# A change to a kernel

A Trainium2 kernel in Tile for eight cores. Each change is traced through the code before it is run; then its result is given, and at the end why.

## The inputs

From the reference program:

~~~python
D_MODEL = 2048
BATCH = 1
SEQ = 256
DEPTH = 1
CTX_LEN = 256
GRID_W = 64
SSM_EXPAND = 2
D_INNER = SSM_EXPAND * D_MODEL
SSM_HEAD_DIM = 64
SSM_HEADS = D_INNER // SSM_HEAD_DIM
SSM_GROUPS = 8
HEADS_PER_GROUP = SSM_HEADS // SSM_GROUPS
SSM_STATE = 128
SSM_CONV = 5
CHUNK = 128
CONV_DIM = D_INNER + 2 * SSM_GROUPS * SSM_STATE
D_CF = D_MODEL
CF_KERNEL = 31
D_FF = -(-8 * D_MODEL // (3 * 256)) * 256
EPS = 1e-6
OFF_Z = D_INNER
OFF_XBC = OFF_Z + CONV_DIM
OFF_DT = OFF_XBC + 2 * SSM_HEADS
OFF_GLU = OFF_DT + 2 * D_CF
D_IN_TOTAL = OFF_GLU + 2 * D_MODEL
kernel_name = "hybrid_ssd_conformer_dit_block"
_first_inputs = setup_float32
_narrow_inputs = setup_float32
~~~

The reference program's inputs, by name, type and shape, before any split over the cores:

~~~text
x: bfloat16 [1, 256, 2048]
c: bfloat16 [1, 2048]
ctx: bfloat16 [1, 256, 2048]
c_ctx: bfloat16 [2048]
w_mod: bfloat16 [1, 2048, 12288]
b_mod: bfloat16 [1, 12288]
norm_mix: bfloat16 [1, 2048]
w_in: bfloat16 [1, 2048, 18560]
ssm_conv_w: bfloat16 [1, 5, 6144]
ssm_conv_b: bfloat16 [1, 6144]
dt_bias: bfloat16 [1, 2, 64]
a_log: bfloat16 [1, 2, 64]
d_skip: bfloat16 [1, 64]
ssm_norm: bfloat16 [1, 4096]
cf_conv_w: bfloat16 [1, 31, 2048]
cf_conv_b: bfloat16 [1, 2048]
cf_ln_g: bfloat16 [1, 2048]
cf_ln_b: bfloat16 [1, 2048]
w_proj_a: bfloat16 [1, 4096, 2048]
w_proj_b: bfloat16 [1, 2048, 2048]
w_out: bfloat16 [1, 2048, 2048]
norm_ffn: bfloat16 [1, 2048]
w_ffn_gate: bfloat16 [1, 2048, 5632]
w_ffn_up: bfloat16 [1, 2048, 5632]
w_ffn_down: bfloat16 [1, 5632, 2048]
norm_final: bfloat16 [2048]
~~~

## The kernel

This version passes the check below. Parts that the changes do not touch are left out, as marked.

~~~python
from concourse import mybir, bass
import contextlib
AX = ("core_a", "core_b", "hbm")
def input_shard_spec():
    col = (None, None, AX)
    return {
        "w_proj_a": col, "w_proj_b": col, "w_out": col,
        "w_ffn_gate": col, "w_ffn_up": col, "w_ffn_down": col,
        "ssm_norm": (None, AX), "d_skip": (None, AX),
        "dt_bias": col, "a_log": col, "cf_conv_w": col,
        "cf_conv_b": (None, AX), "cf_ln_g": (None, AX), "cf_ln_b": (None, AX),
        "norm_ffn": (None, AX), "norm_final": (AX,),
    }
def kernel(tc, ins, outs):
    nc = tc.nc
    bf = mybir.dt.bfloat16
    f32 = mybir.dt.float32
    A = mybir.AluOpType
    F = mybir.ActivationFunctionType
    X = mybir.AxisListType.X
    G = [list(range(8))]
    ds = bass.ds
    V, S, PE, GP, SP = nc.vector, nc.scalar, nc.tensor, nc.gpsimd, nc.sync
    EPS = 1e-6
    with contextlib.ExitStack() as es:
# ... lines 26 to 28 left out
        psum = es.enter_context(tc.psum_pool(name="ps", bufs=1))
        E = mybir.EngineType
        es.enter_context(tc.manual_schedule(engines={E.PE, E.DVE, E.Activation, E.Pool, E.SP}))
        def big(name):
            return psum.tile([128, 512], f32, name=name, tag="big", bufs=6)
        def small(shape, dt, name):
            return psum.tile(shape, dt, name=name, tag="small", bufs=2)
        def wt(shape, name):
            return wpool.tile(shape, bf, name=name, tag="w", bufs=8)
        def at_(shape, dt, name, tag, bufs):
            return apool.tile(shape, dt, name=name, tag=tag, bufs=bufs)
        def L8(shape, name, dt=bf):
            return at_(shape, dt, name, "L8", 5)
        def J4(shape, name, dt=bf):
            return at_(shape, dt, name, "J4", 4)
        def T2(shape, name, dt=f32):
            return at_(shape, dt, name, "T2", 4)
        def T1(shape, name, dt=f32):
# ... lines 47 to 68 stand in the diff
        def ld(out, in_):
            n = out.shape[1]
            if n < 2:
                ld1(out, in_)
                return
            ld1(out[:, 0:n // 2], in_[:, 0:n // 2])
            ld1(out[:, n // 2:n], in_[:, n // 2:n])
        pr2 = ct([52, 128], bf, "pr2")
        alg = ct([128, 16], bf, "alg")
        S.dma_start(out=pr2[0:16], in_=ins["c"][0].rearrange("(k p) -> k p", p=128))
        S.dma_start(out=pr2[16:32], in_=ins["c_ctx"][:].rearrange("(k p) -> k p", p=128))
        S.dma_start(out=pr2[32:48], in_=ins["norm_mix"][0].rearrange("(k p) -> k p", p=128))
        S.dma_start(out=pr2[48:52], in_=ins["ssm_norm"][0].rearrange("(k p) -> k p", p=128))
        ctx_v = ins["ctx"][0].rearrange("(t p) d -> p t d", p=128)
        x_v = ins["x"][0].rearrange("(t p) d -> p t d", p=128)
        rawc = wt([128, 2, 2048], "rawc")
        ld(rawc[:, 0:1], ctx_v[:, 0:1])
        ld(rawc[:, 1:2], ctx_v[:, 1:2])
        pid = nc.sync.partition_id()
        w_mod = ins["w_mod"][0].rearrange("(k p) (s c) -> p k s c", p=128, s=6)
        wm0 = [wt([128, 16, 256], "wm0%d" % s) for s in range(2)]
        def ldm(s, q):
            ld1(wm0[s][:, 8 * q:8 * q + 8], w_mod[:, 8 * q:8 * q + 8, s, ds(pid * 256, 256)])
        ldm(1, 0)
        pcf = ct([11, 256], bf, "pcf")
        pbm = ct([6, 256], bf, "pbm")
        SP.dma_start(out=pbm[:], in_=ins["b_mod"][0].rearrange("(s d) -> s d", s=6)[:, ds(pid * 256, 256)])
        ldm(1, 1)
        cw = ct([6, 768], bf, "cw")
        dtb = ct([128, 16], bf, "dtb")
        dsk = ct([128, 8], bf, "dsk")
# ... lines 100 to 108 stand in the diff
        for q in range(2):
            ld(wbc[:, 8 * q:8 * q + 8, 0:128], w_in[:, 8 * q:8 * q + 8, ds(8192 + pid * 128, 128)])
        rawx = wt([128, 2, 2048], "rawx")
        for t in range(2):
            ld(rawx[:, t:t + 1], x_v[:, t:t + 1])
        wdt = ct([128, 16, 16], bf, "wdt")
        ld(wdt[:, :, 0:8], w_in[:, :, ds(10240 + pid * 8, 8)])
        ld(wdt[:, :, 8:16], w_in[:, :, ds(10304 + pid * 8, 8)])
        for q in range(2):
            ld(wbc[:, 8 * q:8 * q + 8, 128:256], w_in[:, 8 * q:8 * q + 8, ds(9216 + pid * 128, 128)])
# ... lines 119 to 132 left out
        def loadk(name, src, nk=16):
# ... lines 134 to 152 left out
        for u, (k0, n) in enumerate(KS):
            w = wt([128, n, 1408], "wgu%d" % u)
            ld(w[:, :, 0:704], gv[:, k0:k0 + n])
            ld(w[:, :, 704:1408], uv[:, k0:k0 + n])
            wgu.append(w)
            for k in range(k0, k0 + n):
                kmap[k] = (u, k - k0)
        dn_v = ins["w_ffn_down"][0].rearrange("(r k) c -> k r c", r=8)
        wdn = []
        for j in range(3):
            w = wt([128, 2, 8, 256], "wdn%d" % j)
            for i in range(2):
                b = (2 * j + i) * 128
                m = min(128, 704 - b)
                ld(w[0:m, i], dn_v[b:b + m])
            wdn.append(w)
        ident = ct([128, 128], bf, "ident")
        V.memset(ident[:], 0.0)
        GP.affine_select(out=ident[:], in_=ident[:], compare_op=A.not_equal, fill=1.0, base=0, pattern=[[-1, 128]], channel_multiplier=1)
        ones = ct([128, 128], bf, "ones")
        V.memset(ones[:], 1.0)
        onesf = ct([128, 128], f32, "onesf")
        V.memset(onesf[:], 1.0)
        identf = ct([128, 128], f32, "identf")
        mhalf = ct([128, 4], f32, "mhalf")
        V.memset(mhalf[:], -0.5)
        V.tensor_copy(identf[:], ident[:])
        at = [ct([128, 6, 128], bf, "at%d" % c) for c in range(2)]
        for c in range(2):
            V.memset(at[c][64:128, 5], 0.0)
        pidg = nc.gpsimd.partition_id()
        for (o, n, src) in ((0, 512, pidg * 512), (512, 128, 4096 + pidg * 128), (640, 128, 5120 + pidg * 128)):
            GP.dma_start(out=cw[0:5, o:o + n], in_=ins["ssm_conv_w"][0, :, ds(src, n)])
            GP.dma_start(out=cw[5:6, o:o + n], in_=ins["ssm_conv_b"][:, ds(src, n)])
        def tri(name, mult, step, op):
            t = ct([128, 128], bf, name)
            GP.affine_select(out=t[:], in_=ones[:], compare_op=op, fill=0.0, base=0, pattern=[[step, 128]], channel_multiplier=mult)
            return t
        def rsqrt(out, ssum, n):
            V.tensor_scalar(out, ssum, 1.0 / n, EPS, A.mult, A.add)
            GP.tensor_tensor(out, out, mhalf[:, 0:out.shape[1]], A.pow)
        ss = ct([128, 2, 2, 2], f32, "ss")
        rr = ct([128, 2, 2], f32, "rr")
        def square(raw, t, s, eng, lo, hi, col):
            junk = J4([128, 2048], "junk")
            o = ss[:, s, t, col:col + 1]
            if eng is S:
# ... lines 200 to 210 stand in the diff
            for _ in range(n):
                PE.matmul(pw[:], ones[:], ones[:], start=True, stop=True)
        sc = ct([128, 16, 2], bf, "sc")
        pt2p = small([128, 52], bf, "pt2p")
        pt2 = ct([128, 52], f32, "pt2")
        PE.transpose(pt2p[:], pr2[:], ident[0:52, 0:52])
        square(rawc, 0, 0, V, 0, 1024, 0)
        V.tensor_copy(pt2[:], pt2p[:])
        S.activation(sc[:].rearrange("p k v -> p v k"), pt2[:, 0:32].rearrange("p (v k) -> p v k", v=2), F.Silu)
        hTc = L8([128, 16, 256], "hTc")
        mps = small([128, 2, 2, 2], f32, "mps")
        def mod_mm(s):
            for j in range(2):
                for k in range(16):
                    PE.matmul(mps[:, s, j], wm0[s][:, k, j * 128:(j + 1) * 128], sc[:, k],
                              start=(s == 1 and j == 0 and k == 0), stop=(s == 0 and j == 1 and k == 15))
        def norm_half(raw, s, t, m=1024, v=True):
            if v:
                square(raw, t, s, V, 0, m, 0)
            square(raw, t, s, S, m, 2048, 1)
            V.tensor_tensor(rr[:, s, t:t + 1], ss[:, s, t, 0:1], ss[:, s, t, 1:2], A.add)
            rsqrt(rr[:, s, t:t + 1], rr[:, s, t:t + 1], 2048)
            V.tensor_scalar(raw[:, t], raw[:, t], rr[:, s, t:t + 1], None, A.mult)
        norm_half(rawc, 0, 0, v=False)
        norm_half(rawc, 0, 1)
        GP.dma_start(out=pcf[0:7], in_=ins["cf_conv_w"][0, 12:19, :])
        for i, nm in enumerate(("cf_conv_b", "cf_ln_g", "cf_ln_b", "norm_ffn")):
            GP.dma_start(out=pcf[7 + i:8 + i], in_=ins[nm][:, :])
        LE = tri("LE", -1, 1, A.is_ge)
        GE = tri("GE", 1, -1, A.is_ge)
        GT = tri("GT", 1, -1, A.is_gt)
        LT = tri("LT", -1, 1, A.is_gt)
        GP.dma_start(out=dtb[:], in_=ins["dt_bias"][0].rearrange("a b -> (a b)").partition_broadcast(128))
        GP.dma_start(out=alg[:], in_=ins["a_log"][0].rearrange("a b -> (a b)").partition_broadcast(128))
# ... lines 245 to 252 stand in the diff
            else:
                S.copy(hTc[:, 4 * b:4 * b + 4], tp[:])
        pbmp = small([128, 2, 6], bf, "pbmp")
        for j in range(2):
            PE.transpose(pbmp[:, j], pbm[:, j * 128:(j + 1) * 128], ident[0:6, 0:6])
# ... lines 258 to 267 stand in the diff
        for i in range(6):
            PE.transpose(cwp[:, i], cw[:, i * 128:(i + 1) * 128], ident[0:6, 0:6])
        pcfp = small([128, 2, 12], bf, "pcfp")
        for j in range(2):
            PE.transpose(pcfp[:, j, 0:11], pcf[:, j * 128:(j + 1) * 128], ident[0:11, 0:11])
        warm(14)
        V.tensor_copy(cwt[:], cwp[:])
        cdiag = L8([128, 6, 5, 128], "cdiag")
        pad = L8([128, 6, 2, 260], "pad")
        V.memset(pad[:, :, :, 0:2], 0.0)
        V.memset(pad[:, :, :, 258:260], 0.0)
        Ac = ct([128, 2, 16], f32, "Ac")
# ... lines 280 to 293 stand in the diff
        V.tensor_copy(pct[:, :, 0:11], pcfp[:, :, 0:11])
        fdiag = ct([128, 2, 7, 128], bf, "fdiag")
        xbcT = L8([128, 6, 512], "xbcT")
        xtok = [at_([128, 2, 512], bf, "xtok%d" % s, "X2", 2) for s in range(2)]
        btok = ct([128, 4, 128], bf, "btok")
        def project_xs(s, hT):
            ps = [big("pxs") for _ in range(2)]
            for k in range(16):
# ... lines 302 to 313 stand in the diff
            for i in range(n):
                for k in range(16):
                    PE.matmul(pb[:, i * 256:i * 256 + 256], wbc[:, k, i * 128:(i + 1) * 128], hT[:, k], start=(k == 0), stop=(k == 15))
            (S.copy if s == 0 else V.tensor_copy)(pad[:, 4:4 + n, s, 2:258], pb[:, 0:n * 256].rearrange("p (i t) -> p i t", i=n))
        pdt = small([128, 4, 16], f32, "pdt")
# ... lines 319 to 322 left out
        def conv(s, pairs=(0, 2, 4)):
            sl = slice(s * 256, s * 256 + 256)
            nt = 5 if s == 0 else 6
            for i0 in pairs:
                pc = big("pc")
                for i in range(i0, min(nt, i0 + 2)):
                    o = pc[:, (i - i0) * 256:(i - i0) * 256 + 256]
                    for k in range(5):
                        PE.matmul(o, cdiag[:, i, k], pad[:, i, s, k:k + 256], start=(k == 0), stop=(k == 4))
                for i in range(i0, min(nt, i0 + 2)):
                    S.activation(xbcT[:, i, sl], pc[:, (i - i0) * 256:(i - i0) * 256 + 256], F.Silu, bias=cwt[:, i, 5:6])
        def to_tokens(s):
            bp = small([128, 2, 128], bf, "bp")
            for c in range(2):
                PE.transpose(bp[:, c], xbcT[:, 4, (2 * s + c) * 128:(2 * s + c + 1) * 128], ident[:])
            xp = [psum.tile([128, 4, 128], bf, name="xp", tag="big", bufs=6) for _ in range(2)]
            for c in range(2):
                for i in range(4):
                    PE.transpose(xp[c][:, i], xbcT[:, i, (2 * s + c) * 128:(2 * s + c + 1) * 128], ident[:])
# ... lines 342 to 353 stand in the diff
        conv(0, (0,))
# ... lines 355 to 361 stand in the diff
        to_tokens(0)
        an = ct([128, 16], f32, "an")
        dtr = ct([128, 4, 16], f32, "dtr")
        V.tensor_tensor(dtr[:], pdt[:], dtb[:].unsqueeze(1).to_broadcast([128, 4, 16]), A.add)
        dtt = ct([128, 4, 16], f32, "dtt")
        S.activation(dtt[:], dtr[:], F.Softplus)
        S.activation(an[:], alg[:], F.Exp)
        dab = ct([128, 4, 16], bf, "dab")
        V.scalar_tensor_tensor(dab[:], dtt[:], -1.0, an[:].unsqueeze(1).to_broadcast([128, 4, 16]), A.mult, A.mult)
        rdas = {}
        for c, d in ((0, 0), (0, 1), (1, 0), (1, 1)):
            trim = LE if d == 0 else GE
            rda = T2([128, 8, 128], "rda", bf)
            (V if d == 0 else GP).tensor_tensor(
# ... lines 376 to 423 left out
        for d in range(2):
            ps = big("pst")
# ... lines 426 to 499 left out
        def z_chunk(c):
# ... lines 501 to 503 left out
            S.activation(sz[:, c], pz[:], F.Silu)
        gss = ct([128, 2], f32, "gss")
        def g_chunk(c, py):
            g = T1([128, 512], "g", bf)
            V.tensor_tensor(g[:], py[:], sz[:, c], A.mult)
            junk2 = T1([128, 512], "junk2", bf)
            S.activation(junk2[:], g[:], F.Square, accum_out=gss[:, c:c + 1])
            return g
        def g_T(c, g):
            gp = small([128, 4, 128], bf, "gp")
            for i in range(4):
                PE.transpose(gp[:, i], g[:, i * 128:(i + 1) * 128], ident[:])
            gT = ct([128, 514], bf, "gT%d" % c)
            V.tensor_tensor(gT[:, 0:512].rearrange("p (i t) -> p i t", i=4), gp[:], pt2[:, 48:52].unsqueeze(2).to_broadcast([128, 4, 128]), A.mult)
# ... lines 518 to 527 stand in the diff
            o = pcv[:, j * 256:(j + 1) * 256]
            for n, k in enumerate([3, 2, 4, 1, 5, 0, 6]):
                sh = (k - 3) * 64
                a, b = max(0, -sh), min(256, 256 - sh)
                PE.matmul(o[:, a:b], fdiag[:, j, k], glu[:, j, a + sh:b + sh], start=(n == 0), stop=(n == 6))
        for j in range(2):
            o = pcv[:, j * 256:(j + 1) * 256]
            V.tensor_scalar(cv[:, 0, j], o, pct[:, j, 7:8], None, A.add)
            S.activation(cv[:, 1, j], o, F.Square, bias=pct[:, j, 7:8])
# ... lines 537 to 539 left out
        z_chunk(0)
        pst = small([128, 2, 2], f32, "pstat")
        for c in range(2):
            for q in range(2):
                for j in range(2):
# ... lines 545 to 552 stand in the diff
        xd[1, 1] = scaled("xd11", 3, dtt[:, 3, 8:16], V)
        masks(1)
        tg = at_([128, 4, 256], bf, "tg", "X2", 2)
        pgs = {}
        def gates(q, i):
            if i == 0:
                pgs[q] = big("pg")
            pg = pgs[q]
            for k in range(16):
                PE.matmul(pg[:, i * 256:(i + 1) * 256], wga[k // 8][:, k % 8, (2 * q + i) * 128:(2 * q + i + 1) * 128], hTx[:, k], start=(k == 0), stop=(k == 15))
            if i == 1:
                S.activation(fl(tg[:, 2 * q:2 * q + 2]), pg[:], F.Tanh, scale=0.5)
        py0 = y_chunk(0, yos0)
        lsum = ct([128, 4], f32, "lsum")
        V.tensor_reduce(lsum[:], lall[:].rearrange("p r c -> p c r"), X, A.add)
# ... lines 568 to 570 left out
        m2 = ct([128, 2], f32, "m2")
        V.tensor_tensor(m2[:], mr[:, 0], mr[:, 0], A.mult)
        V.scalar_tensor_tensor(mr[:, 1], lv[:, :, 1], 1.0 / 2048, m2[:], A.mult, A.subtract)
        V.tensor_scalar(mr[:, 1], mr[:, 1], 0.0, EPS, A.max, A.add)
        GP.tensor_tensor(mr[:, 1], mr[:, 1], mhalf[:, 0:2], A.pow)
# ... lines 576 to 581 stand in the diff
                dg = T1([128, 128], "dg")
                V.tensor_scalar(dg[:], identf[:], mr[:, q, cc_:cc_ + 1], None, A.mult)
                PE.matmul(pln[:, (2 * q + cc_) * 128:(2 * q + cc_ + 1) * 128], onesf[:], dg[:], start=True, stop=True)
        cfT = ct([128, 2, 256], bf, "cfT")
        V.tensor_tensor(cv[:, 0], cv[:, 0], pln[:, 0:256].unsqueeze(1).to_broadcast([128, 2, 256]), A.subtract)
        V.tensor_tensor(cv[:, 0], cv[:, 0], pln[:, 256:512].unsqueeze(1).to_broadcast([128, 2, 256]), A.mult)
# ... lines 588 to 602 stand in the diff
                PE.transpose(pxr[:, j, c * 128:(c + 1) * 128], xres[:, c, j * 128:(j + 1) * 128], ident[:])
        xrT = ct([128, 2, 256], bf, "xrT")
        V.tensor_copy(xrT[:], pxr[:])
        gb = ct([128, 256], f32, "gb")
        g2d = []
        for j in range(2):
            dg = at_([128, 128], f32, "g2d", "g2d", 2)
            V.tensor_scalar(dg[:], identf[:], mo[:, 3, j:j + 1], None, A.mult)
            g2d.append(dg)
        def g2_rows():
            pgb = small([128, 256], f32, "pgb")
            for j in range(2):
                PE.matmul(pgb[:, j * 128:(j + 1) * 128], onesf[:], g2d[j][:], start=True, stop=True)
            S.copy(gb[:], pgb[:])
# ... lines 617 to 623 left out
        def proj(c):
            tk = slice(c * 128, (c + 1) * 128)
            pyb = big("pyb")
            for j in range(2):
                for k in range(16):
                    PE.matmul(pyb[:, j * 128:(j + 1) * 128], wpb[:, k, j * 128:(j + 1) * 128], cfe[:, k // 2, k % 2, tk], start=(k == 0), stop=(k == 15))
            dg = row_scale(ge[c][:, :, 512:514], 4096, "rg%d" % c)
            prg = small([128, 128], f32, "prg")
            PE.matmul(prg[:], onesf[:], dg[:], start=True, stop=True)
            tga = T1([128, 2, 128], "tga")
            rgs = T1([128, 128], "rgs")
            S.copy(rgs[:], prg[:])
            V.scalar_tensor_tensor(tga[:], tg[:, 0:2, tk], 1.0, rgs[:].unsqueeze(1).to_broadcast([128, 2, 128]), A.add, A.mult)
            mb = T1([128, 2, 128], "mb")
            V.scalar_tensor_tensor(mb[:], tg[:, 2:4, tk], 1.0, pyb[:, 0:256].rearrange("p (j t) -> p j t", j=2), A.add, A.mult)
            pya = big("pya")
            for j in range(2):
                for k in range(32):
                    PE.matmul(pya[:, j * 128:(j + 1) * 128], wpa[k // 16][:, k % 16, j * 128:(j + 1) * 128], ge[c][:, k // 4, (k % 4) * 128:(k % 4) * 128 + 128], start=(k == 0), stop=(k == 31))
            ma = T1([128, 2, 128], "ma")
# ... lines 644 to 657 stand in the diff
            for j in range(2):
                for k in range(16):
                    PE.matmul(po[:, j * 128:(j + 1) * 128], wo[:, k, j * 128:(j + 1) * 128], mev[c][:, k // 2, k % 2], start=(k == 0), stop=(k == 15))
            for j in range(2):
                V.scalar_tensor_tensor(x1T[c][:, j], po[:, j * 128:(j + 1) * 128], g1h[:, j:j + 1], xrT[:, j, tk], A.mult, A.add)
            sq = T1([128, 2, 128], "sq")
            S.activation(sq[:], x1T[c][:], F.Square)
            pay = ct([128, 260], bf, "hpay%d" % c)
            for j in range(2):
                V.tensor_scalar(pay[:, j * 129:j * 129 + 128], x1T[c][:, j], a2[:, j:j + 1], None, A.mult)
            V.tensor_copy(pay[:, 0:258].rearrange("p (j t) -> p j t", j=2)[:, :, 128], mo[:, 1])
            if c == 0:
                g2_rows()
            pxs_ = small([128, 1], f32, "pxss")
            for j in range(2):
# ... lines 673 to 685 stand in the diff
            for c in range(2):
                px1 = small([128, 256], f32, "px1")
                for j in range(2):
                    PE.transpose(px1[:, j * 128:(j + 1) * 128], x1T[c][:, j], identf[:])
                S.copy(x1[:, c], px1[:])
# ... lines 691 to 696 stand in the diff
            prb = small([128, 128], f32, "prb")
            PE.matmul(prb[:], onesf[:], dg[:], start=True, stop=True)
            S.copy(rbs[c][:], prb[:])
# ... lines 700 to 707 stand in the diff
                    for k in range(16):
                        u, kk = kmap[k]
                        lhs = wgu[u][:, kk, q * 704 + ft * 128:q * 704 + ft * 128 + 128] if ft < 5 else wtl[k // 8][:, k % 8]
                        PE.matmul(pgu[:, q * 256:q * 256 + w_], lhs, hev[c][:, k // 2, (k % 2) * 129:(k % 2) * 129 + w_], start=(k == 0), stop=(k == 15))
                if c == 0 and ft in (0, 2):
                    rows(ft // 2)
                pv = pgu[:].rearrange("p (q t) -> p q t", q=2)
                if ft < 5:
                    if c == 0:
                        V.tensor_copy(fbias[:, ft], pv[:, :, 128])
                    sg_ = T1([128, 2, 128], "sg_")
                    V.tensor_tensor(sg_[:], pv[:, :, 0:128], rb[:].unsqueeze(1).to_broadcast([128, 2, 128]), A.mult)
                    sl = T1([128, 128], "sl")
                    S.activation(sl[:], sg_[:, 0], F.Silu, bias=fbias[:, ft, 0:1])
                    V.scalar_tensor_tensor(at[c][:, ft], sg_[:, 1], fbias[:, ft, 1:2], sl[:], A.add, A.mult)
                else:
                    if c == 0:
                        V.tensor_copy(fbias[:, 5, 0:1], pv[:, 0, 128:129])
                    sg_ = T1([128, 128], "sg5")
                    V.tensor_tensor(sg_[:], pv[:, 0, 0:128], rb[:], A.mult)
                    sl = T1([64, 128], "sl5")
                    S.activation(sl[:], sg_[0:64], F.Silu, bias=fbias[0:64, 5, 0:1])
                    up = T1([64, 128], "up5")
                    V.tensor_scalar(up[:], sg_[64:128], fbias[64:128, 5, 0:1], None, A.add)
                    V.tensor_tensor(at[c][0:64, 5], up[:], sl[:], A.mult)
                if c == 0 and ft in (1, 2):
                    for u in range(3 * (ft - 1), 3 * ft):
                        k0, n = KS[u]
                        for k in range(k0, k0 + n):
# ... lines 737 to 771 stand in the diff
~~~

## The check

Each version is built for the chip and then run in the instruction-level simulator with its race detector on. The run must end, and the outputs must be finite and agree with the reference within bounds. A version can fail by a data race, a semaphore race, a deadlock, NaN or inf, wrong values, a read of memory that it has not written, or a refusal by the build. The simulator fills memory that was never written with NaN and refuses most reads of bytes that still belong to an earlier tile. Tile gives a tile its slot at its first write; tiles of one tag take their slots in the order in which the code first writes them, while other ready work may be reordered; a deadlock over slots is found when the kernel is built.

## Change 1, to the kernel above

~~~diff
--- before.py
+++ after.py
@@ -47,22 +47,31 @@
             return at_(shape, dt, name, "T1", 6)
         def ct(shape, dt, name):
             return cpool.tile(shape, dt, name=name)
-        streams = [0]
-        def gather(every, mine, pat="R p f -> S p R f"):
-            streams[0] += 1
-            with tc.collective(replica_groups=G, shared_outs=[every], sems=1, stream="s%d" % (streams[0] % 8)) as cc:
-                inc = cc.remote_dma_broadcast_einops(every, mine, remote_sem=cc.sems[0], repeat=pat)
-                cc.wait_inc(cc.sems[0], inc, acquire=[every])
+        class Exchange:
+            count = 0
+            def __init__(self, *every):
+                Exchange.count += 1
+                self.every = list(every)
+                self.block = tc.collective(replica_groups=G, shared_outs=self.every, sems=len(every), stream="s%d" % (Exchange.count % 4))
+                self.cc = self.block.__enter__()
+                self.n = 0
+            def send(self, mine):
+                cc, e, sem = self.cc, self.every[self.n], self.cc.sems[self.n]
+                inc = cc.remote_dma_broadcast_einops(e, mine, remote_sem=sem, repeat="R p f -> S p R f")
+                cc.wait_inc(sem, inc, acquire=[e])
+                self.n += 1
+                if self.n == len(self.every):
+                    self.block.__exit__(None, None, None)
         def fl(ap):
             return ap.rearrange("p a b -> p (a b)")
+        mall = ct([128, 8, 8], f32, "mall")
+        xmod = Exchange(mall[:])
         dummy = ct([1, 16, 4], bf, "dummy")
         hist = []
         DEPTH = 4
         def ld1(out, in_):
             n = len(hist)
-            if n == 9:
-                SP.dma_start(out=dummy[:, 0:1], in_=hist[5])
-            elif n > 9 and n % 2 == 0:
+            if n > 11 and n % 2 == 0:
                 SP.dma_start(out=dummy[:, n // 2 % 16:n // 2 % 16 + 1], in_=hist[n - DEPTH])
             SP.dma_start(out=out, in_=in_)
             hist.append(out[0:1, 0:1, 0:4])
@@ -100,9 +109,13 @@
         nfin = ct([128, 256], bf, "nfin")
         ldm(0, 0)
         ldm(0, 1)
+        msrc = ct([128, 2, 2, 2], f32, "msrc")
         w_in = ins["w_in"][0].rearrange("(k p) c -> p k c", p=128)
         wxs = [wt([128, 8, 512], "wxs%d" % q) for q in range(2)]
         for q in range(2):
+            if q == 1:
+                hold = ct([1, 8], f32, "hold")
+                SP.dma_start(out=hold[:], in_=msrc[0:1].rearrange("p s j v -> p (s j v)"))
             for hh in range(2):
                 ld(wxs[q][:, 4 * hh:4 * hh + 4], w_in[:, q * 8 + 4 * hh:q * 8 + 4 * hh + 4, ds(4096 + pid * 512, 512)])
         wbc = wt([128, 16, 256], "wbc")
@@ -200,11 +213,13 @@
                 S.activation(junk[:, lo:hi], raw[:, t, lo:hi], F.Square, accum_out=o)
             else:
                 V.scalar_tensor_tensor(junk[:, lo:hi], raw[:, t, lo:hi], 1.0, raw[:, t, lo:hi], A.mult, A.mult, accum_out=o)
-        def transpose_in(raw):
+        def transpose_in(raw, between=None):
             r = [psum.tile([128, 4, 256], bf, name="tp", tag="big", bufs=6) for _ in range(4)]
             for t in range(2):
                 for k in range(16):
                     PE.transpose(r[k // 4][:, k % 4, t * 128:(t + 1) * 128], raw[:, t, k * 128:(k + 1) * 128], ident[:])
+                if t == 0 and between:
+                    between()
             return r
         def warm(n):
             pw = small([128, 128], f32, "pw")
@@ -245,8 +260,7 @@
         GP.dma_start(out=dsk[:], in_=ins["d_skip"][0].partition_broadcast(128))
         GP.dma_start(out=nfin[:], in_=ins["norm_final"][:].partition_broadcast(128))
         warm(60)
-        tps = transpose_in(rawc)
-        mod_mm(1)
+        tps = transpose_in(rawc, lambda: mod_mm(1))
         for b, tp in enumerate(tps):
             if b % 2 == 0:
                 V.tensor_copy(hTc[:, 4 * b:4 * b + 4], tp[:])
@@ -258,10 +272,10 @@
         mod_mm(0)
         pct = ct([128, 2, 18], f32, "pct")
         V.tensor_copy(pct[:, :, 11:17], pbmp[:])
-        msrc = ct([128, 2, 2, 2], f32, "msrc")
         V.tensor_tensor(msrc[:], mps[:], pct[:, :, 11:13].rearrange("p j s -> p s j").unsqueeze(3).to_broadcast([128, 2, 2, 2]), A.add)
-        mall = ct([128, 8, 8], f32, "mall")
-        gather(mall[:], msrc[:].rearrange("p s j v -> p (s j v)"))
+        xmod.send(msrc[:].rearrange("p s j v -> p (s j v)"))
+        lall = ct([128, 8, 4], f32, "lall")
+        xln = Exchange(lall[:])
         mav = mall[:].rearrange("p r (s j v) -> p r s j v", s=2, j=2)
         cwt = ct([128, 6, 6], f32, "cwt")
         cwp = small([128, 6, 6], bf, "cwp")
@@ -280,14 +294,14 @@
         for v in (1, 0):
             V.scalar_tensor_tensor(Ac[:, v].rearrange("p (r j) -> p r j", j=2), mav[:, :, 1, :, v], 1.0,
                                    pt2[:, 32:48].rearrange("p (r j) -> p r j", j=2), A.add, A.mult)
-        def modulate(out, src, k, v):
+        def modulate(out, src, k, v, eng):
             a_, b_ = Ac[:, v, k:k + 1], mav[:, k // 2, 0, k % 2, v:v + 1]
-            if k % 3 < 2:
+            if eng is V:
                 V.tensor_scalar(out, src, a_, b_, A.mult, A.add)
             else:
                 S.activation(out, src, F.Identity, scale=a_, bias=b_)
         for k in range(16):
-            modulate(hTc[:, k], hTc[:, k], k, 1)
+            modulate(hTc[:, k], hTc[:, k], k, 1, V if k % 3 < 2 else S)
         for i in range(6):
             for k in range(5):
                 (GP if i < 3 else V).tensor_scalar(cdiag[:, i, k], ident[:], cwt[:, i, k:k + 1], None, A.mult)
@@ -302,12 +316,8 @@
                 for i in range(4):
                     PE.matmul(ps[i // 2][:, (i % 2) * 256:(i % 2) * 256 + 256], wxs[k // 8][:, k % 8, i * 128:(i + 1) * 128], hT[:, k],
                               start=(k == 0 and i % 2 == 0), stop=(k == 15 and i % 2 == 1))
-            (S.copy if s == 0 else V.tensor_copy)(pad[:, 0:2, s, 2:258], ps[0][:].rearrange("p (i t) -> p i t", i=2))
-            o = pad[:, 2:4, s, 2:258]
-            if s == 0:
-                S.copy(o, ps[1][:].rearrange("p (i t) -> p i t", i=2))
-            else:
-                V.tensor_copy(o, ps[1][:].rearrange("p (i t) -> p i t", i=2))
+            for q in range(2):
+                (S.copy if s == 0 else V.tensor_copy)(pad[:, 2 * q:2 * q + 2, s, 2:258], ps[q][:].rearrange("p (i t) -> p i t", i=2))
         def project_bc(s, hT):
             n = 1 if s == 0 else 2
             pb = big("pb")
@@ -342,12 +352,19 @@
             S.copy(xtok[s][:, 0].rearrange("p (i n) -> p i n", i=4), xp[0][:])
             V.tensor_copy(btok[:, 2 * s:2 * s + 2], bp[:])
             V.tensor_copy(xtok[s][:, 1].rearrange("p (i n) -> p i n", i=4), xp[1][:])
+        square(rawx, 0, 1, S, 1280, 2048, 1)
         project_xs(0, hTc)
+        square(rawx, 1, 1, S, 1280, 2048, 1)
         square(rawx, 0, 1, V, 0, 1280, 0)
+        def norm_sum(t):
+            V.tensor_tensor(rr[:, 1, t:t + 1], ss[:, 1, t, 0:1], ss[:, 1, t, 1:2], A.add)
+            rsqrt(rr[:, 1, t:t + 1], rr[:, 1, t:t + 1], 2048)
+        norm_sum(0)
         square(rawx, 1, 1, V, 0, 1280, 0)
+        V.tensor_scalar(rawx[:, 0], rawx[:, 0], rr[:, 1, 0:1], None, A.mult)
+        norm_sum(1)
+        V.tensor_scalar(rawx[:, 1], rawx[:, 1], rr[:, 1, 1:2], None, A.mult)
         project_bc(0, hTc)
-        norm_half(rawx, 1, 0, 1280, v=False)
-        norm_half(rawx, 1, 1, 1280, v=False)
         for j in range(2):
             for k in range(7):
                 GP.tensor_scalar(fdiag[:, j, k], ident[:], pct[:, j, k:k + 1], 0.5, A.mult, A.mult)
@@ -355,7 +372,7 @@
         hTx = L8([128, 16, 256], "hTx")
         tps = transpose_in(rawx)
         for k in range(16):
-            modulate(hTx[:, k], tps[k // 4][:, k % 4], k, 0)
+            modulate(hTx[:, k], tps[k // 4][:, k % 4], k, 0, S if 4 <= k < 8 or k >= 14 else V)
         conv(0, (2, 4))
         project_dt(0, hTc)
         project_dt(1, hTx)
@@ -518,10 +535,6 @@
             V.tensor_copy(gT[:, 512:513], gss[:, c:c + 1])
             V.tensor_tensor(gT[:, 513:514], gss[:, c:c + 1], gT[:, 512:513], A.subtract)
             return gT
-        def g_send(c, gT):
-            gec = L8([128, 8, 514], "ge%d" % c)
-            gather(gec[:], gT[:])
-            return gec
         cv = J4([128, 2, 2, 256], "cv", f32)
         pcv = big("pcv")
         for j in range(2):
@@ -545,8 +558,11 @@
                     PE.matmul(pst[:, c, q:q + 1], cv[:, q, j, c * 128:(c + 1) * 128], onesf[:, 0:1], start=(j == 0), stop=(j == 1))
         lst = ct([128, 4], f32, "lst")
         S.copy(lst[:], fl(pst[:]))
-        lall = ct([128, 8, 4], f32, "lall")
-        gather(lall[:], lst[:])
+        xln.send(lst[:])
+        ge = [L8([128, 8, 514], "ge0")]
+        cfe = L8([128, 8, 2, 256], "cfe")
+        ge.append(L8([128, 8, 514], "ge1"))
+        xg = Exchange(ge[0][:], cfe[:].rearrange("p r j t -> p r (j t)"), ge[1][:])
         z_chunk(1)
         dx.append(scaled("dx1", 3, dsk[:], V))
         xd[1, 0] = scaled("xd10", 3, dtt[:, 3, 0:8], V)
@@ -576,6 +592,7 @@
         g0 = g_chunk(0, py0)
         gates(1, 0)
         gT0 = g_T(0, g0)
+        xg.send(gT0[:])
         pln = big("pln")
         for q in range(2):
             for cc_ in range(2):
@@ -588,15 +605,16 @@
         for j in range(2):
             S.activation(cfT[:, j], cv[:, 0, j], F.Silu, scale=pct[:, j, 8:9], bias=pct[:, j, 9:10])
         gates(1, 1)
-        ge = [g_send(0, gT0)]
-        cfe = L8([128, 8, 2, 256], "cfe")
-        gather(cfe[:].rearrange("p r j t -> p r (j t)"), fl(cfT[:]))
+        xg.send(fl(cfT[:]))
         py1 = y_chunk(1, yos1)
         g1 = g_chunk(1, py1)
         gates(0, 0)
         gT1 = g_T(1, g1)
         gates(0, 1)
-        ge.append(g_send(1, gT1))
+        xg.send(gT1[:])
+        mev = [J4([128, 8, 2, 128], "mev%d" % c) for c in range(2)]
+        hev = [J4([128, 8, 260], "hev%d" % c) for c in range(2)]
+        xm = Exchange(*[m[:].rearrange("p r j t -> p r (j t)") for m in mev], *[h[:] for h in hev])
         pxr = small([128, 2, 256], bf, "pxr")
         for j in range(2):
             for c in range(2):
@@ -644,14 +662,12 @@
             V.tensor_tensor(fl(ma[:]), pya[:, 0:256], fl(tga[:]), A.mult)
             mT = ct([128, 2, 128], bf, "mT%d" % c)
             V.tensor_tensor(mT[:], ma[:], mb[:], A.add)
-            mec = J4([128, 8, 2, 128], "mev%d" % c)
-            gather(mec[:].rearrange("p r j t -> p r (j t)"), fl(mT[:]))
-            return mec
-        mev = [proj(c) for c in range(2)]
+            xm.send(fl(mT[:]))
+        for c in range(2):
+            proj(c)
         g1h = ct([128, 2], f32, "g1h")
         V.tensor_scalar(g1h[:], mo[:, 0], 0.5, None, A.mult)
         x1T = [ct([128, 2, 128], f32, "x1T%d" % c) for c in range(2)]
-        hev = []
         def w_out(c):
             tk = slice(c * 128, (c + 1) * 128)
             po = big("pout")
@@ -673,13 +689,9 @@
                 PE.matmul(pxs_[:], sq[:, j], onesf[:, 0:1], start=(j == 0), stop=(j == 1))
             V.tensor_copy(pay[:, 258:259], pxs_[:])
             V.tensor_tensor(pay[:, 259:260], pxs_[:], pay[:, 258:259], A.subtract)
-            return pay
-        def h_send(c, pay):
-            hec = J4([128, 8, 260], "hev%d" % c)
-            gather(hec[:], pay[:])
-            hev.append(hec)
-        h_send(0, w_out(0))
-        h_send(1, w_out(1))
+            xm.send(pay[:])
+        w_out(0)
+        w_out(1)
         dg_rows = [row_scale(hev[0][:, :, 258:260], 2048, "rx0")]
         x1 = at_([128, 2, 256], f32, "x1", "M2", 4)
         def x1_tokens():
@@ -691,6 +703,9 @@
         fbias = ct([128, 6, 2], f32, "fbias")
         wtl = [at_([128, 8, 128], bf, "wtl%d" % i, "M2", 4) for i in range(2)]
         ae = []
+        for c in range(2):
+            ae.append((L8([128, 8, 4, 128], "ae0%d" % c), J4([128, 8, 2, 128], "ae1%d" % c)))
+        xa = Exchange(*[t[:].rearrange("p r i t -> p r (i t)") for c in range(2) for t in ae[c]])
         rbs = [ct([128, 128], f32, "rb%d" % c) for c in range(2)]
         def rows(c):
             dg = dg_rows[0] if c == 0 else row_scale(hev[c][:, :, 258:260], 2048, "rx%d" % c)
@@ -700,8 +715,6 @@
         def ffn(c):
             w_ = 129 if c == 0 else 128
             rb = rbs[c]
-            a0 = L8([128, 8, 4, 128], "ae0%d" % c)
-            a1 = J4([128, 8, 2, 128], "ae1%d" % c)
             for ft in range(6):
                 pgu = big("pgu")
                 for q in range(2 if ft < 5 else 1):
@@ -737,35 +750,57 @@
                             V.tensor_copy(wtl[k // 8][:, k % 8, 0:64], wgu[u][:, k - k0, 640:704])
                             S.copy(wtl[k // 8][:, k % 8, 64:128], wgu[u][:, k - k0, 1344:1408])
                 if ft == 3:
-                    gather(a0[:].rearrange("p r i t -> p r (i t)"), at[c][:, 0:4].rearrange("p i t -> p (i t)"))
-            gather(a1[:].rearrange("p r i t -> p r (i t)"), at[c][:, 4:6].rearrange("p i t -> p (i t)"))
-            ae.append((a0, a1))
+                    xa.send(at[c][:, 0:4].rearrange("p i t -> p (i t)"))
+            xa.send(at[c][:, 4:6].rearrange("p i t -> p (i t)"))
         ffn(0)
         x1_tokens()
         ffn(1)
         out_v = outs[0][0].rearrange("(t p) d -> p t d", p=128)
-        fss = ct([128, 2], f32, "fss")
-        for c in range(2):
+        halves = [(0, 0, 256), (1, 0, 128), (1, 128, 128)]
+        xe = [J4([128, 8, 258], "x2a0"), J4([128, 8, 2, 130], "x2a1")]
+        xf = Exchange(xe[0][:], xe[1][:, :, 0, 0:128], xe[1][:, :, 1])
+        x2 = [T1([128, 256], "x2") for c in range(2)]
+        fss = ct([128, 4], f32, "fss")
+        pay = [ct([128, 258], bf, "pay%d" % c) for c in range(2)]
+        rf = [ct([128, 1], f32, "rf%d" % c) for c in range(2)]
+        fin = [J4([128, 2048], "fin") for c in range(2)]
+        def down(n):
+            c, o, w = halves[n]
             pd = big("pd")
             for ft in range(6):
                 m = 128 if ft < 5 else 64
                 for r in range(8):
                     l_ = ae[c][0][:, r, ft] if ft < 4 else ae[c][1][0:m, r, ft - 4]
-                    PE.matmul(pd[:, 0:256], l_, wdn[ft // 2][0:m, ft % 2, r], start=(ft == 0 and r == 0), stop=(ft == 5 and r == 7))
-            x2 = T1([128, 256], "x2")
-            V.tensor_tensor(x2[:], pd[:, 0:256], gb[:], A.mult)
-            V.tensor_tensor(x2[:], x2[:], x1[:, c], A.add)
+                    PE.matmul(pd[:, 0:w], l_, wdn[ft // 2][0:m, ft % 2, r, o:o + w], start=(ft == 0 and r == 0), stop=(ft == 5 and r == 7))
+            e = slice(o, o + w)
+            V.tensor_tensor(x2[c][:, e], pd[:, 0:w], gb[:, e], A.mult)
+            V.tensor_tensor(x2[c][:, e], x2[c][:, e], x1[:, c, e], A.add)
             junk4 = T1([128, 256], "junk4", bf)
-            S.activation(junk4[:], x2[:], F.Square, accum_out=fss[:, c:c + 1])
-            pay = ct([128, 258], bf, "pay%d" % c)
-            V.tensor_tensor(pay[:, 0:256], x2[:], nfin[:], A.mult)
-            V.tensor_copy(pay[:, 256:257], fss[:, c:c + 1])
-            V.tensor_tensor(pay[:, 257:258], fss[:, c:c + 1], pay[:, 256:257], A.subtract)
-            x2a = J4([128, 8, 258], "x2a")
-            gather(x2a[:], pay[:])
-            rf = ct([128, 1], f32, "rf%d" % c)
-            V.tensor_reduce(rf[:], x2a[:, :, 256:258], mybir.AxisListType.XY, A.add)
-            rsqrt(rf[:], rf[:], 2048)
-            fin = J4([128, 2048], "fin")
-            V.tensor_scalar(fin[:].rearrange("p (r n) -> p r n", r=8), x2a[:, :, 0:256], rf[:], None, A.mult)
-            SP.dma_start(out=out_v[:, c], in_=fin[:])
+            S.activation(junk4[:, e], x2[c][:, e], F.Square, accum_out=fss[:, n:n + 1])
+            V.tensor_tensor(pay[c][:, e], x2[c][:, e], nfin[:, e], A.mult)
+            if n != 1:
+                if n == 2:
+                    V.tensor_tensor(fss[:, 2:3], fss[:, 1:2], fss[:, 2:3], A.add)
+                V.tensor_copy(pay[c][:, 256:257], fss[:, n:n + 1])
+                V.tensor_tensor(pay[c][:, 257:258], fss[:, n:n + 1], pay[c][:, 256:257], A.subtract)
+            xf.send(pay[c][:] if n == 0 else pay[c][:, 0:128] if n == 1 else pay[c][:, 128:258])
+        def finish(c):
+            st_ = xe[0][:, :, 256:258] if c == 0 else xe[1][:, :, 1, 128:130]
+            V.tensor_reduce(rf[c][:], st_, mybir.AxisListType.XY, A.add)
+            rsqrt(rf[c][:], rf[c][:], 2048)
+        def store(c):
+            for q in range(2):
+                f = fin[c][:, q * 1024:(q + 1) * 1024].rearrange("p (r h n) -> p r h n", r=4, h=2)
+                if c == 0:
+                    src = xe[0][:, 4 * q:4 * q + 4, 0:256].rearrange("p r (h n) -> p r h n", h=2)
+                else:
+                    src = xe[1][:, 4 * q:4 * q + 4, :, 0:128]
+                V.tensor_scalar(f, src, rf[c][:], None, A.mult)
+                (SP if q == 0 else S).dma_start(out=out_v[:, c, q * 1024:(q + 1) * 1024], in_=fin[c][:, q * 1024:(q + 1) * 1024])
+        down(0)
+        down(1)
+        finish(0)
+        down(2)
+        store(0)
+        finish(1)
+        store(1)
~~~

### Trace

1. The hunks in order.
- Helpers: `gather` becomes class `Exchange`, which opens `tc.collective` in `__init__`, has one semaphore per output, four stream names, and closes at the last `send`. `mall` moves up and `xmod` opens at once. The throttle in `ld1` starts at n = 12.
- Loads: `msrc` moves up. A new SP DMA `hold <- msrc[0:1]` sits between the `wxs` halves.
- `transpose_in` gets a `between` callback, and `mod_mm(1)` runs after the t = 0 transposes.
- `xmod.send`; `lall` and `xln` follow.
- `modulate` takes an engine; the evacuations in `project_xs` become a loop.
- The squares and norms of `rawx` are reordered (tag J4, `ss`, `rr`).
- `g_send` goes; `xln.send`; `ge`, `cfe` (L8) and `xg` are made early; three sends.
- `mev`, `hev` (J4) and `xm`: four sends, in `proj` and `w_out`.
- `ae` (L8, J4) and `xa`: four sends.
- Tail: `down` in three pieces, `xf`, `finish`, `store`.

2. Pairing of sends with outputs. `send` uses `self.every[self.n]` and then adds one.
`xg` lists ge0, cfe, ge1; the sends are gT0, cfT, gT1.
`xm` lists mev0, mev1, hev0, hev1; the sends come from proj(0), proj(1), w_out(0), w_out(1).
`xa` lists ae00, ae10, ae01, ae11; ffn(0) sends `at[0][:, 0:4]` and then `4:6`, and ffn(1) does the same.
`xf` lists xe0, then two slices of xe1 with widths 128 and 130; the payloads are 258, 128 and 130 wide. All match. Each block closes at its last send, before the next `Exchange` opens: xmod, then xln, then xg, xm, xa, xf.

3. Can two waits share a semaphore? `sems=len(every)` and `self.cc.sems[self.n]` give each send of a block its own. Stream names run s1, s2, s3, s0, s1, s2; a name returns only after its earlier block has left. No printed line makes two sends of one block share a count.

4. L8, five slots. The order is hTc, cdiag, pad, xbcT, hTx, then ge0, cfe, ge1, ae00, ae01. Opening `xg` needs the first three free. The printed reads of hTc end at `project_dt(0, hTc)`; the second conv is in left-out lines, so the end of cdiag and pad cannot be quoted. hTx stays live through `gates(0, 1)` and is only replaced by ae01, after `w_out(1)`. The printed lines show no cycle.

5. J4, four slots. mev0, mev1, hev0, hev1 open after `cfT` has taken its last read of `cv`. ae10 and ae11 replace mev0 and mev1, whose reads end in `w_out`. xe0 and xe1 replace hev0 and hev1, read last in ffn(0) and ffn(1), before `xf`. fin0 and fin1 replace ae10 and ae11, last read in `down(0)` and `down(2)`; their first writes are in `store`, later. The largest tile stays at 8·260·2 = 4160 bytes.

6. The `ld1` throttle. At n = 12 it reads `hist[8]`, an earlier load's destination, into `dummy[:, 6:7]`. At n = 14 it reads hist[10] into index 7. Index 0 returns at n = 32. Each source was written by a DMA issued earlier in the code, so it is a read after a write. It closes.

7. The `hold` DMA. The lines are:
`msrc = ct([128, 2, 2, 2], f32, "msrc")`
`hold = ct([1, 8], f32, "hold")`
`SP.dma_start(out=hold[:], in_=msrc[0:1].rearrange("p s j v -> p (s j v)"))`
The shapes agree: 2·2·2 = 8 floats on one partition, f32 to f32, so there is no cast. The question is who writes msrc before this read. At trip q = 0 the loop issues two `ld` calls; at q = 1 it reaches the DMA. Between the `ct` call and that DMA only weight loads into `wxs[0]` are issued.

8. The only printed write of msrc is `V.tensor_tensor(msrc[:], mps[:], pct[...], A.add)`, well over a hundred lines later in the code, after `mod_mm(0)`. The tile is new, private to this use, and its name does not exist before the `ct` call, so no left-out line above can have filled it. No left-out line lies between the allocation and the DMA in this hunk.

9. Could the DMA still wait for the later add, as its name suggests? Dependencies are recorded as each instruction is traced. When the DMA is traced, the access history of msrc is empty, so there is no write for it to follow. When the add is traced, it finds an earlier reader and becomes the write that waits for the read. The edge runs from the DMA to the add, the reverse of a hold. The SP queue does not stop there; the DMA goes out early, over bytes that nobody wrote. The tile does not even have a slot, since that comes with the first write.

10. Does it matter that `hold` is never read? The values reach no output, so arithmetic would be unharmed. The check nevertheless fails a version for the read itself: a read of unwritten memory is a listed failure, and the source here is either without a slot or filled with NaN. A refusal or a slot deadlock at the build would be the same fault met sooner.

11. PE reorder. `mod_mm(1)` between the transposes writes `mps` (tag small) while `tp` tiles are of tag big, so they lie in other banks. The Trainium skill's PSUM page says that a start clears only the bank that holds its output, on the quadrants written. The start is still at s = 1, j = 0, k = 0, and `mod_mm(0)` follows later. It closes.

12. The `rawx` norms. Both S squares (1280:2048) and both V squares (0:1280) come before the scaling of the same token half; `norm_sum(0)` follows the two partial sums for t = 0, `norm_sum(1)` those for t = 1. Each scaling in place comes after its `rr` column. It closes.

13. Tail. `down(1)` and `down(2)` write disjoint columns of x2[1] and pay[1]. `fss[:, 2:3]` becomes fss1 + fss2 before the payload's statistic. xe1[:, :, 0, 128:130] is never written, and neither `st_` nor `src` reads it. The T1 pool sees two x2 and three junk4, five of six slots. It closes.

14. Weighing. The regrouped exchanges, slots and tail hold on the printed lines. The `hold` DMA reads msrc before its only write in code order, on every schedule, and nothing can order it after that write. The forecast is a failure by a read of never-written memory; a build deadlock over the slotless tile is the nearest alternative.

Verdict before the run: it reads memory that it has not written, or goes out of bounds (chance of passing: 6 in 100).

### Result

The version read memory that it had not written, or went out of bounds.

~~~text
concourse.bass_interp.WorkerFailure: Worker process crashed during simulation: 1 (exit code 1), 2 (exit code 1), 3 (exit code 1), 4 (exit code 1), 5 (exit code 1), 6 (exit code 1), 7 (exit code 1), 8 (exit code 1)
Worker 1 raised RuntimeError: Attempt to read data for sbuf tensor msrc_137 (id: 19) accessed memory that's uninitialized
(The other workers' errors are in this exception's `raised`, and on stderr.)
~~~

## Trying a fix

Steps 7 to 9 found it: worker 1's msrc_137 is the msrc that the hold DMA reads before its only write. The SP hold needs a source already written in code order; the last modulation load, ldm(0, 1), supplies wm0[0], keeping later loads behind the modulation weights.

~~~diff
--- before.py
+++ after.py
@@ -115,6 +115,6 @@
         for q in range(2):
             if q == 1:
-                hold = ct([1, 8], f32, "hold")
-                SP.dma_start(out=hold[:], in_=msrc[0:1].rearrange("p s j v -> p (s j v)"))
+                hold = ct([1, 8], bf, "hold")
+                SP.dma_start(out=hold[:], in_=wm0[0][0:1, 15, 0:8])
             for hh in range(2):
                 ld(wxs[q][:, 4 * hh:4 * hh + 4], w_in[:, q * 8 + 4 * hh:q * 8 + 4 * hh + 4, ds(4096 + pid * 512, 512)])
~~~

The slice lies in the half that ldm(0, 1) loads, so the read follows a recorded write and waits for it. Both sides are eight bf16 elements, so no cast arises. The load behind it needs no later instruction, so the hold adds no cycle; the slot's next tile merely waits for one more reader. The early stop may have hidden a fault in the regrouped exchanges, which is the main remaining risk. Chance of passing: 77 in 100.

The patched version passed the check.

The run confirms that `hold` was the unwritten read and that no fault that the check reports hid behind it; nothing ran on a chip. The patch cures the read but gives up the gate on `msrc`. By its source the DMA waits for the load of `ldm(0, 1)`. That is `hist[5]`, which the removed `if n == 9:` line waited for one load earlier.

## Why change 1 failed

The rule that decides is in the code order and in the check: a read follows only writes already traced, and reading unwritten memory is a failure. Before the change every throttle DMA in `ld1` read an entry of `hist`, and `ld1` appends an entry only after it has issued that load, so each source had its write behind it.

On a chip (not run) the early DMA would copy arbitrary bytes into `hold`, which nothing reads, so by the code only the checker objects; the intended hold on the loads would simply be missing.

The trace in hindsight. The forecast was right. Steps 7 to 9 decided it.

Step 4 is false in its order "hTc, cdiag, pad": by first write `pad` (the `V.memset`) comes before `cdiag`; the three needed slots are the same. Step 6 is false in "Index 0 returns at n = 32": with the throttle starting at n = 12, index 0 is first used there. Neither touches the finding.

The slotless-tile deadlock weighed in steps 10 and 14 did not occur: the kernel built and the simulator reached the read. Step 4 left the end of `cdiag` and `pad` open, resting on left-out lines; the patched version keeps those tiles and passed the simulator.

To carry over. When a DMA is added to hold a queue until some tile is ready, check that the tile's write stands before the DMA in the code; a DMA placed before that write does not wait for it, and reads what the tile held before or, as here, bytes that nobody wrote.
